# A change to a kernel

A Trainium2 kernel in raw Bass. Each change is traced through the code before it is run; then its result is given, and at the end why.

## The inputs

From the reference program:

~~~python
D_MODEL = 2048
BATCH = 1
SEQ = 256
DEPTH = 1
CHUNK = 64
EPS = 1e-6
ATTN_HEADS = 16
ATTN_KV_HEADS = 2
ATTN_HEAD_DIM = 64
ATTN_GROUP = ATTN_HEADS // ATTN_KV_HEADS
ATTN_WIDTH = ATTN_HEADS * ATTN_HEAD_DIM
ATTN_KV_WIDTH = ATTN_KV_HEADS * ATTN_HEAD_DIM
WINDOW = 128
WINDOW_CHUNKS = WINDOW // CHUNK
HG_WIDTH = D_MODEL - ATTN_WIDTH
HG_EXPAND = 128
HG_HEADS = HG_WIDTH // HG_EXPAND
HG_KEY_DIM = HG_EXPAND
HG_VAL_DIM = HG_WIDTH // HG_HEADS
HG_KEY_WIDTH = HG_HEADS * HG_KEY_DIM
D_MIX = ATTN_WIDTH + HG_WIDTH
D_FF = 5632
CONV_WIDTH = 3
SPLIT_SIZES = (ATTN_WIDTH, ATTN_KV_WIDTH, ATTN_KV_WIDTH, HG_KEY_WIDTH, HG_KEY_WIDTH, HG_WIDTH, HG_WIDTH)
SPLIT_POINTS = tuple(int(s) for s in np.cumsum(SPLIT_SIZES)[:-1])
D_IN_PROJ = int(sum(SPLIT_SIZES))
kernel_name = "hybrid_swa_hgrn2_convffn"
_drawn_inputs = setup_inputs
def setup_inputs(seed: int = 0) -> dict:
    key = jax.random.key(seed)
    ks = jax.random.split(key, 16)
    nrm = jax.random.normal
    return {
        "x": nrm(ks[0], (BATCH, SEQ, D_MODEL), jnp.float32),
        "attn_norm": 1.0 + 0.02 * nrm(ks[1], (DEPTH, D_MODEL), jnp.float32),
        "w_in": nrm(ks[2], (DEPTH, D_MODEL, D_IN_PROJ), jnp.float32) * D_MODEL ** -0.5,
        "q_norm": 1.0 + 0.02 * nrm(ks[3], (DEPTH, ATTN_HEAD_DIM), jnp.float32),
        "k_norm": 1.0 + 0.02 * nrm(ks[4], (DEPTH, ATTN_HEAD_DIM), jnp.float32),
        "attn_sinks": 0.5 * nrm(ks[5], (DEPTH, ATTN_HEADS), jnp.float32),
        "hg_lb_logits": 0.5 * nrm(ks[6], (DEPTH + 1, HG_KEY_WIDTH), jnp.float32),
        "hg_norm": 1.0 + 0.02 * nrm(ks[7], (DEPTH, HG_VAL_DIM), jnp.float32),
        "w_out": nrm(ks[8], (DEPTH, D_MIX, D_MODEL), jnp.float32) * D_MIX ** -0.5,
        "ffn_norm": 1.0 + 0.02 * nrm(ks[9], (DEPTH, D_MODEL), jnp.float32),
        "w_ffn_up": nrm(ks[10], (DEPTH, D_MODEL, 2 * D_FF), jnp.float32) * D_MODEL ** -0.5,
        "ffn_conv_w": nrm(ks[11], (DEPTH, CONV_WIDTH, 2 * D_FF), jnp.float32) * CONV_WIDTH ** -0.5,
        "ffn_conv_b": 0.01 * nrm(ks[12], (DEPTH, 2 * D_FF), jnp.float32),
        "w_ffn_down": nrm(ks[13], (DEPTH, D_FF, D_MODEL), jnp.float32) * D_FF ** -0.5,
    }
def setup_inputs(seed=0):
    import zlib
    import numpy as np
    out = dict(_drawn_inputs(seed))
    spreads = {}
    factors = {'attn_norm': 3.967,
     'q_norm': 8.0,
     'k_norm': 8.0,
     'attn_sinks': 8.0,
     'hg_norm': 6.236,
     'ffn_norm': 11.593,
     'ffn_conv_b': 24.499}
    for name, (base, spread) in spreads.items():
        noise = np.random.default_rng([zlib.crc32(name.encode()), seed]).standard_normal(out[name].shape)
        drawn = base * np.exp(spread * noise) if base else spread * noise
        out[name] = __import__('jax').numpy.asarray(drawn.astype(out[name].dtype))
    for name, factor in factors.items():
        out[name] = (out[name] * factor).astype(out[name].dtype)
    return out
~~~

## The kernel

This version passes the check below. Parts that the changes do not touch are left out, as marked.

~~~python
import concourse.bass as bass
from concourse import mybir
from contextlib import ExitStack
F32 = mybir.dt.float32
F32R = mybir.dt.float32r
I32 = mybir.dt.int32
ACT = mybir.ActivationFunctionType
ALU = mybir.AluOpType
AX = mybir.AxisListType.X
P = 128
D_MODEL, SEQ, CHUNK = 2048, 256, 64
EPS = 1e-6
HEADS, KV_HEADS, HEAD_DIM = 16, 2, 64
HG_HEADS, HG_DIM = 8, 128
# ... lines 15 to 17 left out
TT = SEQ // P
RING = 4
# ... lines 20 to 22 left out
GC = 256
GT = 512
Q_GROUPS = HEADS * HEAD_DIM // GC
PAIRS = HG_HEADS // 2
# ... lines 27 to 34 left out
NARROW = 32
NL = len(LEVELS)
HALF = P // 2
# ... lines 38 to 42 left out
Q_F0 = 1 + Q_GROUPS
# ... lines 44 to 57 left out
def hybrid_layer(nc, x, attn_norm, w_in, q_norm, k_norm, sinks, lb_logits, hg_norm, w_out,
                 ffn_norm, w_up, conv_w, conv_b, w_down, out):
    ctx = ExitStack()
    with ctx:
        def sb(name, shape, dt=F32):
            return ctx.enter_context(nc.sbuf_tensor(name, shape, dt))
        def sem(name):
            return ctx.enter_context(nc.semaphore(name))
# ... lines 66 to 76 left out
        head_mean = sb("head_mean", [P, P])
# ... lines 78 to 80 left out
        eps = sb("eps", [P, 1])
# ... lines 82 to 89 left out
        q_eps = sb("q_eps", [P, TT])
        q_scale = sb("q_scale", [P, 2, TT, 2])
        ss = sb("ss", [P, TT])
        ss_part = sb("ss_part", [P, TT, OUT_GROUPS])
        x_rms_row = sb("x_rms_row", [P, SEQ])
# ... lines 95 to 101 left out
        C_BIAS = N_SMALL
# ... lines 103 to 124 left out
        U = sb_at(place, "U", [P, 2, SEQ + 2])
# ... lines 126 to 131 left out
        QE = sb_at(place, "QE", [P, 2, SEQ])
# ... lines 133 to 135 left out
        SG = sb_at(place, "SG", [P, 2 * SEQ])
        SQ = sb_at(place, "SQ", [P, 2 * SEQ])
        RS = sb_at(place, "RS", [P, 2 * SEQ])
# ... lines 139 to 155 left out
        QN = sb_at(place, "QN", [P, 2, SEQ])
# ... lines 157 to 167 left out
        bank = [ctx.enter_context(nc.psum_tensor(f"bank{i}", [P, 512], F32)) for i in range(8)]
# ... lines 169 to 171 left out
        units_used = sem("units_used")
# ... lines 173 to 183 left out
        w_in_taken = sem("w_in_taken")
# ... lines 185 to 191 left out
        att_squared, att_mean, att_ln, att_rs, k_normed = (
            sem("att_squared"), sem("att_mean"), sem("att_ln"), sem("att_rs"), sem("k_normed"))
# ... lines 194 to 201 left out
        att_hi, att_lo = sem("att_hi"), sem("att_lo")
# ... lines 203 to 209 left out
        halves_copied, halves_added = sem("halves_copied"), sem("halves_added")
# ... lines 211 to 228 left out
        def pair_of(group):
            b = 2 * ((group + 1) % BANK_PAIRS)
            return bank[b], bank[b + 1]
# ... lines 232 to 244 stand in the diff
        IG_QUADS = [Q_F0 + 4 * j + c for j in range(PAIRS) for c in (2, 3)]
        OF_I, OF_G = slice(0, GC), slice(GC, 2 * GC)
        CROSS, WITHIN = slice(P, 2 * P), 2 * P
# ... lines 248 to 258 left out
        def _(sp):
# ... lines 260 to 282 left out
            sp.dma_start(sink[:, :], sinks.broadcast_to([P, HEADS])).then_inc(conv_loaded, 16)
            with sp.Fori(0, Q_GROUPS) as g:
# ... lines 285 to 292 left out
            load_channels(Q_F0, w_in_v, COL_HF)
            load_channels(Q_F0 + 1, w_in_v, COL_HQ)
            with sp.Fori(0, PAIRS - 1) as j:
                load_i_and_g(j * 4 + Q_F0 + 2, j)
                load_channels(j * 4 + Q_F0 + 4, w_in_v, j * GC + COL_HF + GC)
                load_channels(j * 4 + Q_F0 + 5, w_in_v, j * GC + COL_HQ + GC)
            load_i_and_g(Q_OUT - 2, PAIRS - 1)
# ... lines 300 to 312 left out
        def _(pool):
            pool.sem_inc(units_split, RING)
            pool.sem_inc(units_used, RING)
# ... lines 316 to 322 left out
            pool.memset(eps[:, :], EPS)
# ... lines 324 to 346 left out
            def make_penalty(n):
                pool.tensor_scalar(penalty[:, n % PENALTIES, :], dist[:, :], 2.0 ** (-8.0 * (n + 1) / HEADS), None,
                                   ALU.mult).then_inc(penalties_made, 1)
# ... lines 350 to 358 left out
        def _(act):
# ... lines 360 to 364 left out
            def make_hi(quad, i):
                act.wait_ge(loaded[i], loads_until(quad) * 16)
                act.wait_ge(units_used, quad * RING + i + 1)
                act.copy(w_hi[:, i, :], raw[:, i, :]).then_inc(units_hi, 1)
            def inverse_rms(t, n):
                act.activation(ss[:, t:t + 1], ss[:, t:t + 1], ACT.Ln, scale=1.0 / D_MODEL,
                               bias=eps[:, :]).then_inc(x_rms, 1)
# ... lines 372 to 398 left out
            act.copy(w_hi[:, 0, 0:HALF_UNIT], raw[:, 0, 0:HALF_UNIT]).then_inc(half_hi, 1)
            act.copy(w_hi[:, 0, HALF_UNIT:], raw[:, 0, HALF_UNIT:]).then_inc(units_hi, 1)
# ... lines 401 to 421 left out
            def spread_row(n):
                act.wait_ge(row_spread, n + 1)
                act.activation(x_rms_row[:, :], bank[6][:, 0:SEQ], ACT.Identity, scale=float(HG_DIM))\
                    .then_inc(row_made, 1)
# ... lines 426 to 432 stand in the diff
                if g:
# ... lines 434 to 440 stand in the diff
            act.wait_ge(w_in_taken, 1)
            act.activation(SQ[:, 0:SEQ], FE[:, 0, :], ACT.Square).then_inc(att_squared, 1)
            make_hi(2, 0)
            k_rms()
            act.wait_ge(v_transposed, 1)
# ... lines 446 to 451 stand in the diff
                if g >= 2:
                    act.wait_ge(p_scaled, (g - 2) * 4 + h + 1)
                act.activation(PR[:, h, 0:P], PR[:, h, 0:P], ACT.Exp, bias=top[:, h, 0:1],
                               accum_out=den[:, g % 2, 0, h:h + 1])
                act.activation(PR[:, h, P:KEYS], PR[:, h, P:KEYS], ACT.Exp, bias=top[:, h, 1:2],
                               accum_out=den[:, g % 2, 1, h:h + 1]).then_inc(exp_made, 1)
                act.activation(exp_sink[:, g % 2, :, h], top[:, h, :], ACT.Exp, bias=sink[:, n:n + 1])\
                    .then_inc(sink_made, 1)
            def copy_pt(g):
                if g >= 2:
                    act.wait_ge(pv_made, g - 1)
                for half in range(2):
                    act.wait_ge(p_transposed, g * 4 + half + 3)
                    act.copy(PT[:, g % 2, :, half, :, :].rearrange("p k a q -> p a k q"),
                             bank_p[half][:, :].rearrange("p (a k q) -> p a k q", a=2, k=2)).then_inc(pt_made, 1)
            def att_mix_hi(g):
                act.wait_ge(pv_made, g + 1)
                act.copy(mix[:, 2 * g:2 * g + 2, 0:SEQ], banks_o_att[g][:, :].rearrange("p (a t) -> p a t", a=2))\
                    .then_inc(att_hi, 1)
            def attention(g, quad):
                act.wait_ge(w_in_taken, quad)
                act.activation(SQ[:, :], QN[:, :, :].rearrange("p a t -> p (a t)"), ACT.Square)\
                    .then_inc(att_squared, 1)
                make_hi(quad + 1, 0)
                make_hi(quad + 1, 1)
# ... lines 477 to 490 stand in the diff
                act.wait_ge(w_in_taken, taken)
                act.activation(SG[:, :], src, ACT.Exp, scale=-1.0).then_inc(sg_exp, 1)
            def hg_mix_hi(j):
# ... lines 494 to 496 left out
                               ACT.Identity, scale=cols[:, HG_GAIN:HG_GAIN + 1]).then_inc(hg_hi, 1)
            def sigmoid_rest(n):
                act.wait_ge(sg_clamped, n + 1)
# ... lines 500 to 511 stand in the diff
                sigmoid_rest(j * 3)
                if attention_ends:
                    copy_pt(Q_GROUPS - 1)
                act.wait_ge(sg_made, j * 3 + 1)
                for h in range(2):
                    act.activation(FE[:, h, :], SG[:, h * SEQ:(h + 1) * SEQ], ACT.Identity,
                                   scale=one_lb[:, bass.ds(j * 2 + h, 1)],
                                   bias=lb[:, bass.ds(j * 2 + h, 1)]).then_inc(forget_scaled, 1)
                make_hi(quad + 1, 1)
                if attention_ends:
                    att_mix_hi(Q_GROUPS - 2)
                else:
                    hg_mix_hi(j - 1)
                act.wait_ge(forget_made, j + 1)
                act.activation(LF[:, :], FE[:, :, :].rearrange("p a t -> p (a t)"), ACT.Ln)\
                    .then_inc(log_made, 1)
# ... lines 528 to 535 stand in the diff
                act.activation(e, e, ACT.Exp).then_inc(decays_made, 1)
            def i_slot(j, quad):
                sigmoid_exp(Q_F0 + 2 * j + 2, QE[:, :, :].rearrange("p a t -> p (a t)"))
# ... lines 539 to 552 left out
            def f_slot_of_next(j, quad, last=False):
                act.wait_ge(units_used, (quad + 1) * RING)
# ... lines 555 to 559 left out
                for t in range(TT):
                    done = act.activation(SG[:, t * GC:(t + 1) * GC], bank_ig[j][t][:, OF_G], ACT.Exp,
# ... lines 562 to 567 left out
                for n in range(TT * 2):
                    done = act.activation(SQ[:, n * P:(n + 1) * P], bank_o[:, n * P:(n + 1) * P], ACT.Square,
# ... lines 570 to 572 left out
                act.activation(o_ss[:, :], o_ss[:, :], ACT.Ln, scale=1.0 / HG_DIM, bias=eps[:, :])\
                    .then_inc(o_ln, 1)
                act.wait_ge(o_ln, j + 1)
# ... lines 576 to 582 stand in the diff
                i_slot(j, j * 4 + Q_F0 + 2)
                g_slot(j, j * 4 + Q_F0 + 3)
                f_slot_of_next(j, j * 4 + Q_F0 + 4)
                q_slot(j + 1, j * 4 + Q_F0 + 5)
            i_slot(PAIRS - 1, Q_OUT - 2)
            g_slot(PAIRS - 1, Q_OUT - 1)
            f_slot_of_next(PAIRS - 1, Q_OUT, last=True)
            hg_mix_hi(PAIRS - 1)
            def second_norm(n):
# ... lines 592 to 596 left out
                for t in range(TT):
                    second_hi_round(n, t, (CHUNKS + n) * TT + t, bank[4 + t])
# ... lines 599 to 618 left out
            def last_tap(n, ab, g):
                act.wait_ge(groups_evacuated, n + BANK_PAIRS + G_UP + 1)
                for c in range(2):
                    col = g * 2 + ab * (N_CONV // 2) + c
                    act.activation(C[:, ab, c, :], U[:, c, 2:SEQ + 2], ACT.Identity,
                                   scale=cols[:, bass.ds(col + conv_col(2), 1)],
                                   bias=cols[:, bass.ds(col + C_BIAS, 1)]).then_inc(tap2, 1)
# ... lines 626 to 635 left out
            def b_work(g, quad):
# ... lines 637 to 641 left out
                act.copy(gated[:, bass.ds(g * 2, 2), 0:SEQ], C[:, 1, :, :]).then_inc(gated_hi, 1)
# ... lines 643 to 664 left out
        def _(dve):
# ... lines 666 to 669 left out
            def evacuate(group, n, units, dst):
                dve.wait_ge(units_used, units + RING)
                b0, b1 = pair_of(group)
                dve.tensor_reduce(dst[:, 0, :], b0[:, :].rearrange("p (h t) -> p t h", h=2), AX, ALU.add)
                dve.tensor_reduce(dst[:, 1, :], b1[:, :].rearrange("p (h t) -> p t h", h=2), AX, ALU.add)\
                    .then_inc(u_summed, 1)
                dve.wait_ge(u_summed, n + 1)
                dve.tensor_tensor(dst, dst, x_rms_row[:, :].rearrange("p (c t) -> p c t", c=1)
                                  .broadcast_to([P, 2, SEQ]), ALU.mult).then_inc(groups_evacuated, 1)
            def second_lo_round(k, t, n, out_b):
                dve.wait_ge(h_hi, n + 1)
                for i in range(4):
                    col = X_GAIN[1] + 4 * k + i
                    tokens = slice(t * P, (t + 1) * P)
                    last = dve.scalar_tensor_tensor(hs[:, 4 * k + i, SEQ + t * P:SEQ + (t + 1) * P],
                                                    out_b[:, i * P:(i + 1) * P], cols[:, col:col + 1],
                                                    hs[:, 4 * k + i, tokens].bitcast(F32),
                                                    ALU.mult, ALU.subtract)
                last.then_inc(h_lo, 1)
            def first_lo(n):
                dve.wait_ge(h_hi, n + 1)
                for i in range(2):
                    tile = 2 * n + i
                    last = dve.scalar_tensor_tensor(hs[:, tile, SEQ:2 * SEQ],
# ... lines 694 to 696 left out
                                                    ALU.mult, ALU.subtract)
                last.then_inc(h_lo, 1)
            def take(quad, src, dst):
                dve.wait_ge(units_used, (quad + 2) * RING)
                dve.tensor_tensor(dst, src[:, :].rearrange("p (a t) -> p a t", a=2),
# ... lines 702 to 718 stand in the diff
            last.then_inc(banks_cleared, 1)
            dve.memset(head_mean[:, :], 0.0).then_inc(mean_cleared, 1)
            dve.wait_ge(mean_cleared, 1)
            for h in range(2):
                s = slice(h * HEAD_DIM, (h + 1) * HEAD_DIM)
                dve.memset(head_mean[s, s], 1.0 / HEAD_DIM)
            dve.wait_ge(rows_transposed, 1)
            dve.tensor_copy(cols[:, 0:KT], bank[0][:, 0:KT]).then_inc(cols_made, 1)
# ... lines 727 to 744 left out
            dve.scalar_tensor_tensor(dist[:, 0:P], far, -1.0, far, ALU.mult, ALU.min).then_inc(dist_made, 1)
            dve.scalar_tensor_tensor(dist[second, P:KEYS], far[second], -1.0, far[second], ALU.mult, ALU.min)
            dve.wait_ge(dist_made, 2)
            dve.scalar_tensor_tensor(dist[first, P:KEYS], later, -1.0, later, ALU.mult, ALU.min)\
# ... lines 749 to 759 left out
            dve.tensor_scalar(q_eps[:, :], ss[:, :], EPS / D_MODEL, EPS * EPS, ALU.mult, ALU.add).then_inc(x_summed, 1)
            dve.wait_ge(cols_made, 2)
            l0, l1 = cols[:, LB:LB + HG_HEADS], cols[:, LB + HG_HEADS:LB + 2 * HG_HEADS]
            dve.scalar_tensor_tensor(qk_gain[:, :], cols[:, Q_GAIN:Q_GAIN + 1], HEAD_DIM ** -0.5,
                                     cols[:, K_GAIN:K_GAIN + 1], ALU.mult, ALU.mult)
            dve.tensor_scalar(neg_sink[:, :], sink[:, :], -1.0, None, ALU.mult)
# ... lines 766 to 774 left out
            dve.tensor_tensor(lb[:, :], lb_t[:, 1, :], lb_t[:, 0, :], ALU.mult).then_inc(param_step, 1)
            dve.wait_ge(param_step, 5)
            dve.tensor_scalar(one_lb[:, :], lb[:, :], -1.0, 1.0, ALU.mult, ALU.add).then_inc(params_made, 1)
# ... lines 778 to 780 left out
            take(0, bank[0], FE[:, :, :])
# ... lines 782 to 784 left out
            dve.scalar_tensor_tensor(QN[:, 0, :], FE[:, 0, :], qk_gain[:, :], RS[:, 0:SEQ],
                                     ALU.mult, ALU.mult).then_inc(k_normed, 1)
            dve.wait_ge(k_normed, 1)
            for g in range(KV_HEADS):
                for half in range(2):
# ... lines 790 to 796 stand in the diff
                first = g * 4 + 2 * pair
                dve.wait_ge(scores_made, g * 4 + 4)
                dve.wait_ge(att_rs, g + 2)
                for half in range(2):
                    h, n = 2 * pair + half, first + half
# ... lines 802 to 804 left out
                    for t in range(TT):
                        k = slice(t * P, (t + 1) * P)
                        last = dve.scalar_tensor_tensor(PR[:, h, k],
                                                        bank_s[half][:, pair * KEYS + t * P:pair * KEYS + (t + 1) * P],
                                                        q_scale[:, pair, t, half:half + 1],
                                                        penalty[:, n % PENALTIES, k], ALU.mult, ALU.add)
# ... lines 811 to 814 left out
                tops = top[:, 2 * pair:2 * pair + 2, :]
                dve.tensor_reduce(tops, PR[:, 2 * pair:2 * pair + 2, :].rearrange("p h (t k) -> p h t k", t=TT),
                                  AX, ALU.max).then_inc(max_made, 1)
                dve.wait_ge(max_made, g * 2 + pair + 1)
                dve.scalar_tensor_tensor(tops, tops, -1.0,
                                         neg_sink[:, first:first + 2].rearrange("p (h t) -> p h t", t=1)
                                         .broadcast_to([P, 2, TT]), ALU.mult, ALU.min).then_inc(top_made, 1)
            def scale_p(g, pair):
                n = g * 2 + pair
                d = den[:, g % 2, :, 2 * pair:2 * pair + 2]
                dve.wait_ge(sink_made, g * 4 + 2 * pair + 2)
                dve.tensor_tensor(d, d, exp_sink[:, g % 2, :, 2 * pair:2 * pair + 2], ALU.add)\
                    .then_inc(den_summed, 1)
                dve.wait_ge(den_summed, n + 1)
                dve.reciprocal(d, d).then_inc(den_inverted, 1)
                dve.wait_ge(den_inverted, n + 1)
                for h in (2 * pair, 2 * pair + 1):
                    p = PR[:, h, :].rearrange("p (t k) -> p t k", t=TT)
                    dve.tensor_tensor(p, p, den[:, g % 2, :, h:h + 1].broadcast_to([P, TT, P]), ALU.mult)\
                        .then_inc(p_scaled, 1)
            def att_mix_lo(g):
                dve.wait_ge(att_hi, g + 1)
                dve.tensor_tensor(mix[:, 2 * g:2 * g + 2, SEQ:2 * SEQ],
                                  banks_o_att[g][:, :].rearrange("p (a t) -> p a t", a=2),
# ... lines 839 to 858 stand in the diff
            def hg_mix_lo(j):
                dve.wait_ge(hg_hi, j + 1)
                rows_of = slice(2 * j + KT // 2, 2 * j + 2 + KT // 2)
                dve.scalar_tensor_tensor(mix[:, rows_of, SEQ:2 * SEQ],
                                         bank_o[:, :].rearrange("p (a t) -> p a t", a=2),
                                         cols[:, HG_GAIN:HG_GAIN + 1], mix[:, rows_of, 0:SEQ].bitcast(F32),
                                         ALU.mult, ALU.subtract).then_inc(hg_lo, 1)
            def clamp(n):
                dve.wait_ge(sg_exp, n + 1)
                dve.tensor_scalar(SG[:, :], SG[:, :], EXP_MAX, None, ALU.min).then_inc(sg_clamped, 1)
            def left_exponents(l):
                w = (LEVELS + [P])[l]
                b_left, _ = halves(B[:, :], w)
                r = b_left[:, :, w - 1:w].broadcast_to([P, SEQ // w, w])
                return dve.tensor_tensor(E[:, l, 0, :].rearrange("p (n w) -> p n w", w=w), r, b_left,
                                         ALU.subtract)
            def right_exponents(l):
                w = LEVELS[l]
                b_left, b_right = halves(B[:, :], w)
                r = b_left[:, :, w - 1:w].broadcast_to([P, SEQ // w, w])
                return dve.tensor_tensor(E[:, l, 1, :].rearrange("p (n w) -> p n w", w=w), b_right, r,
                                         ALU.subtract)
            def scale_k(l):
# ... lines 882 to 884 left out
                return dve.tensor_tensor(x_left, k_left, E[:, l, 0, :].rearrange("p (n w) -> p n w", w=w),
                                         ALU.mult)
            def scale_q(l):
                w = (LEVELS + [P])[l]
                _, q_right = halves(QE[:, :, :].rearrange("p a t -> p (a t)"), w)
# ... lines 890 to 898 stand in the diff
                fe = FE[:, :, :].rearrange("p a t -> p (a t)")
                dve.tensor_scalar(fe, fe, FORGET_MIN, None, ALU.max).then_inc(forget_made, 1)
                dve.wait_ge(forget_made, j + 1)
                dve.tensor_scalar(K[:, :, :].rearrange("p a t -> p (a t)"), fe, -1.0, 1.0,
                                  ALU.mult, ALU.add).then_inc(k_made, 1)
                make_lo(quad + 1, 1)
                if attention_ends:
                    att_mix_lo(Q_GROUPS - 2)
# ... lines 907 to 910 left out
                dve.tensor_tensor_scan(B[:, :], tile_start[:, :], LF[:, :], 0.0, ALU.mult, ALU.add)\
# ... lines 912 to 914 left out
                for l in range(4):
                    left_exponents(l)
                    last = right_exponents(l)
# ... lines 918 to 926 stand in the diff
                dve.tensor_tensor(centre, in_blocks[:, :, 1:2], in_blocks[:, :, 2:3], ALU.add)\
                    .then_inc(centre_made, 1)
                for l in range(4, NL):
# ... lines 930 to 933 left out
                dve.scalar_tensor_tensor(QB[:, :].rearrange("p (n w) -> p n w", w=BLOCK), in_blocks, 2.0,
                                         centre.broadcast_to([P, 2 * SEQ // BLOCK, BLOCK]),
                                         ALU.mult, ALU.subtract).then_inc(exponents_made, 1)
            def i_slot(j, quad):
# ... lines 938 to 944 left out
                q = QE[:, :, :].rearrange("p a t -> p (a t)")
                dve.tensor_tensor(q, q, SG[:, :], ALU.mult).then_inc(silu_q, 1)
# ... lines 947 to 950 left out
                dve.tensor_tensor(E[:, NL, 0, :].rearrange("p (h t) -> p h t", h=2), K[:, :, 0:P],
                                  E[:, NL, 0, :].rearrange("p (h t) -> p h t", h=2), ALU.mult)
                dve.tensor_tensor(KB[:, :], K[:, :, :].rearrange("p a t -> p (a t)"), KB[:, :], ALU.mult)
# ... lines 954 to 957 left out
                dve.tensor_tensor(QB[:, :], q, QB[:, :], ALU.mult).then_inc(q_scaled, 1)
                make_lo(quad + 1, 3)
            def gather_scores(j, h):
# ... lines 961 to 963 left out
                banks = bank_scores[h]
                b, at = level_columns(NL - 1)
                for t in range(TT):
                    last = dve.tensor_copy(ST[0:HALF, h, t, HALF:P],
                                           banks[b][COLUMN_TILES[t], at + t * HALF:at + (t + 1) * HALF])
                last.then_inc(st_written, 1)
                dve.tensor_copy(ST[:, h, TT, :], banks[1][:, CROSS])
                for l, w in enumerate(MASKED_LEVELS):
# ... lines 972 to 975 left out
                    dve.copy_predicated(
# ... lines 977 to 979 left out
                        banks[b][:, at:at + P].rearrange("p (n w) -> p n w", w=w)).then_inc(st_written, 1)
                dve.wait_ge(st_written, (n + 1) * NL)
                dve.sem_inc(st_turn, 1)
                dve.copy_predicated(st, block_mask[:, :, :].rearrange("p t c -> p (t c)").bitcast(I32),
                                    banks[1][:, WITHIN:WITHIN + TT * P]).then_inc(st_made, 1)
# ... lines 985 to 991 left out
            def f_slot_of_next(j, quad, last=False):
# ... lines 993 to 995 left out
                for t in range(TT):
                    last_of = dve.scalar_tensor_tensor(GE[:, t, :], bank_ig[j][t][:, OF_G], ss[:, t:t + 1],
                                                       SG[:, t * GC:(t + 1) * GC], ALU.mult, ALU.mult)
# ... lines 999 to 1002 left out
                for t in range(TT):
                    for h in range(2):
                        n = t * 2 + h
                        last_of = dve.scalar_tensor_tensor(OG[:, t, h, :], bank_o[:, n * P:(n + 1) * P],
                                                           o_ss[:, n:n + 1], GE[:, t, h * P:(h + 1) * P],
                                                           ALU.mult, ALU.mult)
# ... lines 1009 to 1015 stand in the diff
                i_slot(j, j * 4 + Q_F0 + 2)
                g_slot(j, j * 4 + Q_F0 + 3)
                f_slot_of_next(j, j * 4 + Q_F0 + 4)
                q_slot(j + 1, j * 4 + Q_F0 + 5)
            i_slot(PAIRS - 1, Q_OUT - 2)
            g_slot(PAIRS - 1, Q_OUT - 1)
            f_slot_of_next(PAIRS - 1, Q_OUT, last=True)
            hg_mix_lo(PAIRS - 1)
            def add_to_x(group, units, n):
                dve.wait_ge(units_used, units + RING)
# ... lines 1026 to 1029 left out
            def second_norm(n):
                for t in range(TT):
                    second_lo_round(n, t, (CHUNKS + n) * TT + t, bank[4 + t])
# ... lines 1033 to 1051 left out
            def taps(n, ab, g, quad):
                dst = U[:, :, 2:SEQ + 2]
                evacuate(G_UP + ab, n, (n + Q_UP + 1) * RING, dst)
                make_lo(quad, 0)
                for tap, before, after in ((1, tap2, tap1), (0, tap1, tap0)):
                    for c in range(2):
                        col = g * 2 + ab * (N_CONV // 2) + c + conv_col(tap)
                        dve.wait_ge(before, n * 2 + c + 1)
                        dve.scalar_tensor_tensor(C[:, ab, c, :], U[:, c, tap:tap + SEQ],
                                                 cols[:, bass.ds(col, 1)], C[:, ab, c, :],
                                                 ALU.mult, ALU.add).then_inc(after, 1)
# ... lines 1063 to 1067 left out
            def b_work(g, quad):
# ... lines 1069 to 1073 left out
                dve.tensor_tensor(b, a, b, ALU.mult).then_inc(ab_made, 1)
# ... lines 1075 to 1092 left out
            for t in range(TT):
                if t == 0:
                    dve.wait_ge(first_tile_done, OUT_GROUPS)
                else:
                    dve.wait_ge(units_used, Q_DOWN * RING + OUT_GROUPS * DOWN_UNITS + RING)
# ... lines 1098 to 1100 left out
        def _(pe):
            def transpose(dst, src, n=P):
                return pe.transpose(dst, src, ident[0:n, 0:n])
# ... lines 1104 to 1121 left out
            def unit_channels(quad, i, banks):
                pe.wait_ge(units_split, quad * RING + i + 1 + RING)
                def high(first, final):
                    for k in range(4):
                        for b in range(2):
                            c = slice(k * GC + b * P, k * GC + (b + 1) * P)
                            m = pe.matmul(banks[b][:, :], w_hi[:, i, c], hs[:, 4 * i + k, :],
                                          start=(first and k == 0), stop=(final and k == 3))
                    return m
                def low(first, final):
                    for k in range(4):
                        for b in range(2):
                            c = slice(k * GC + b * P, k * GC + (b + 1) * P)
                            m = pe.matmul(banks[b][:, 0:SEQ], w_lo[:, i, c], hs[:, 4 * i + k, 0:SEQ],
                                          start=(first and k == 0), stop=(final and k == 3))
                    return m
                if i % 2 == 0:
                    high(i == 0, False)
                    last = low(False, False)
                else:
                    low(False, False)
                    last = high(False, i == RING - 1)
                last.then_inc(units_used, 1)
            def k_tile_w_in(i, tile, k, dst):
                x_hi, x_lo = hs[:, tile, 0:SEQ], hs[:, tile, SEQ:2 * SEQ]
                for b in range(2):
                    c = slice(k * GC + b * P, k * GC + (b + 1) * P)
                    o = dst[:, b * SEQ:(b + 1) * SEQ]
# ... lines 1150 to 1155 left out
            def unit_w_in(quad, i, dst):
                pe.wait_ge(units_split, quad * RING + i + 1 + RING)
                for k in range(4):
                    last = k_tile_w_in(i, 4 * i + k, k, dst)
                last.then_inc(units_used, 1)
            def unit_tokens(quad, i, group, src, k0, k_all, signal_first_tile=False):
                pe.wait_ge(units_split, quad * RING + i + 1 + RING)
                banks = pair_of(group)
                for t in range(TT):
                    for k in range(2):
                        hi, lo = w_hi[:, i, k * GT:(k + 1) * GT], w_lo[:, i, k * GT:(k + 1) * GT]
                        x_hi = src[:, k0 + k, t * P:(t + 1) * P]
                        x_lo = src[:, k0 + k, SEQ + t * P:SEQ + (t + 1) * P]
                        pe.matmul(banks[t][:, :], x_hi, hi, start=(k0 + k == 0), stop=False)
                        pe.matmul(banks[t][:, :], x_hi, lo, start=False, stop=False)
                        last = pe.matmul(banks[t][:, :], x_lo, hi, start=False, stop=(k0 + k == k_all - 1))
                    if t == 0 and signal_first_tile:
                        last.then_inc(first_tile_done, 1)
                last.then_inc(units_used, 1)
# ... lines 1175 to 1179 left out
            transpose(bank[0][:, 0:KT], rows[0:KT, 0, :], KT).then_inc(rows_transposed, 1)
# ... lines 1181 to 1187 left out
            def first_unit(i):
                for k in range(4):
# ... lines 1190 to 1199 left out
                    last = k_tile_w_in(i, 4 * i + k, k, bank[0])
                last.then_inc(units_used, 1)
# ... lines 1202 to 1215 left out
                        last = transpose(bank_rows[:, at:at + N_CONV], rows[0:N_CONV, 1 + c, :], N_CONV)
                    last.then_inc(rows_transposed, 1)
            def spread_rms(n):
# ... lines 1219 to 1235 stand in the diff
                pe.wait_ge(kz_made, 4)
                if g:
                    pe.wait_ge(biased, g * 4)
                rows_of = [slice(half * HEAD_DIM, (half + 1) * HEAD_DIM) for half in range(2)]
                for pair in range(2):
                    for t in range(TT):
                        at = pair * KEYS + t * P
                        for half in range(2):
                            r = rows_of[half]
                            for c in range(2):
                                queries = slice(t * P + c * CHUNK, t * P + (c + 1) * CHUNK)
                                first_key = (CHUNK + c * CHUNK) if t else 0
                                last = pe.matmul(bank_s[half][c * CHUNK:(c + 1) * CHUNK, at:at + P],
                                                 QN[r, pair, queries],
# ... lines 1250 to 1253 left out
            def mean_of_queries(g):
                pe.wait_ge(att_squared, g + 2)
                pe.wait_ge(att_ln, g + 1)
                one_column_a_head = head_mean[:, :].rearrange("p (b d) -> p b d", b=2)[:, :, 0:1]
                for pair in range(2):
# ... lines 1259 to 1265 stand in the diff
                if g:
                    pe.wait_ge(pt_made, 2 * g)
                for h in range(4):
                    at = (h // 2) * KEYS
                    pe.wait_ge(p_scaled, g * 4 + h + 1)
                    transpose(bank_p[h % 2][:, at:at + P], PR[:, h, 0:P])
# ... lines 1272 to 1279 stand in the diff
                c = slice(kv * HEAD_DIM, (kv + 1) * HEAD_DIM)
                o = [banks_o_att[g][half * HEAD_DIM:(half + 1) * HEAD_DIM, :]
                     .rearrange("p (a t q) -> p a t q", a=2, t=TT) for half in range(2)]
                for half in range(2):
                    pe.matmul(o[half][:, :, 0, :], vt[:, 0, c], PT[:, g % 2, 0, half, :, :], start=True, stop=True)
                for part in range(2):
                    q = slice(part * CHUNK, (part + 1) * CHUNK)
                    for half in range(2):
                        last = pe.matmul(o[half][:, :, 1, q], vt[:, 1 + part, c], PT[:, g % 2, 1, half, :, q],
# ... lines 1289 to 1298 stand in the diff
                    pe.wait_ge(vt_made, 1)
                mean_of_queries(g)
# ... lines 1301 to 1308 stand in the diff
                pe.wait_ge(units_split, quad * RING + i + 1 + RING)
                for t in range(TT):
                    for k in range(2):
# ... lines 1312 to 1318 left out
                last.then_inc(units_used, 1)
            def q_slot(j, quad):
                pe.wait_ge(silu_g, j)
                for i in range(RING):
                    unit_channels(quad, i, banks_q[j])
                    if i == 0:
                        turn_output(j - 1)
            def i_slot(j, quad):
                pe.wait_ge(w_in_taken, Q_F0 + 2 * j + 1)
                for i in range(RING):
                    unit_i_and_g(quad, i, j, i)
            def head_scores():
# ... lines 1331 to 1334 left out
                for h in range(2):
                    for t in range(TT):
                        token, right = h * SEQ + t * P, (h * TT + t) * HALF
                        b, at = level_columns(NL - 1)
                        at += t * HALF
                        pe.matmul(bank_scores[h][b][COLUMN_TILES[t], at:at + HALF],
                                  XK[:, NL - 1, token:token + HALF],
                                  E[:, NL - 1, 1, right:right + HALF], start=True, stop=True)
                for l in reversed(range(NL - 1)):
                    b, at_l = level_columns(l)
                    for h in range(2):
                        for t in range(TT):
                            token, right = h * SEQ + t * P, (h * TT + t) * HALF
                            at = at_l + t * HALF
                            for s in COLUMN_TILES if 2 * LEVELS[l] > NARROW else NARROW_TILES:
                                q = slice(s.start // 2, s.stop // 2)
                                pe.matmul(bank_scores[h][b][s, at + q.start:at + q.stop],
                                          XK[:, l, token + s.start:token + s.stop],
                                          E[:, l, 1, right + q.start:right + q.stop], start=True, stop=True)
                for h in range(2):
                    for t in range(TT):
                        token, at = h * SEQ + t * P, WITHIN + t * P
                        for s in NARROW_TILES:
                            last = pe.matmul(bank_scores[h][1][s, at + s.start:at + s.stop],
                                             KB[:, token + s.start:token + s.stop],
                                             QB[:, token + s.start:token + s.stop], start=True, stop=True)
                    last.then_inc(levels_made, 1)
            def g_slot(j, quad):
# ... lines 1363 to 1368 left out
                else:
                    pe.wait_ge(att_lo, Q_GROUPS)
# ... lines 1371 to 1388 left out
            def f_slot_of_next(j, quad):
                pe.wait_ge(w_in_taken, Q_F0 + 2 * j + 2)
                for i in range(RING):
                    unit_channels(quad, i, banks_f[j + 1])
# ... lines 1393 to 1405 stand in the diff
                f_slot_of_next(j, j * 4 + Q_F0 + 4)
                q_slot(j + 1, j * 4 + Q_F0 + 5)
            i_slot(PAIRS - 1, Q_OUT - 2)
            g_slot(PAIRS - 1, Q_OUT - 1)
            pe.wait_ge(att_lo, Q_GROUPS)
            pe.wait_ge(st_made, 2 * PAIRS - 1 + FREE)
            for n in range(OUT_GROUPS):
                pe.wait_ge(groups_evacuated, G_OUT + n + 1)
                for u in range(KT // 2):
# ... lines 1415 to 1417 left out
                    if n == 0 and u == 1:
                        output(PAIRS - 1)
                    if n == 0 and u == 3:
                        turn_output(PAIRS - 1)
# ... lines 1422 to 1424 left out
            for i in range(RING):
                pe.wait_ge(h_lo, (CHUNKS + i + 1) * TT)
                unit_channels(Q_UP, i, pair_of(G_UP))
# ... lines 1428 to 1430 left out
            for i in range(RING):
                unit_channels(Q_UP + 1, i, pair_of(G_UP + 1))
                if i == 0:
                    spread_rms(1)
            with pe.Fori(1, UP_GROUPS) as g:
                for ab in range(2):
                    pe.wait_ge(groups_evacuated, g * 2 + ab + G_UP + 1)
                    for i in range(RING):
                        unit_channels(g * 2 + ab + Q_UP, i, pair_of(G_UP + ab))
# ... lines 1440 to 1469 left out
~~~

## The check

Each version is built for the chip and then run in the instruction-level simulator with its race detector on. The run must end, and the outputs must be finite and agree with the reference within bounds. A version can fail by a data race, a semaphore race, a deadlock, NaN or inf, wrong values, a read of memory that it has not written, or a refusal by the build. The simulator fills memory that was never written with NaN and refuses most reads of bytes that still belong to an earlier tile. The race detector takes semaphore waits and drains, with what follows from them, as order. Queue order serves between TensorE's matmuls and transposes, except in the row-tile case below; on another engine it does not order a compute instruction's write after an earlier compute instruction's read, whatever the distance. It also counts as data races, when nothing orders them, two engines on one PSUM bank and 32-partition quadrant, reads included; two matmuls from different row tiles of one tiling mode into one bank and quadrant; and two Pool instructions in which different Q7 cores both read or both write the same 16 partitions, the cores being counted from each operand's start partition. A wait on an engine's compute instruction covers its earlier compute instructions. Most reads of SBUF or PSUM bytes last written under another tensor's name are refused, padding included.

## Change 1, to the kernel above

~~~diff
--- before.py
+++ after.py
@@ -232,13 +232,15 @@
         bank_x = [bank[4], bank[5], bank[6], bank[7], bank[1], bank[2], bank[3], bank[4]]
         X_BANKS = 7
         bank_rows = bank[5]
-        bank_s, bank_p, bank_m = bank[2:4], bank[4:6], bank[7]
-        banks_o_att = [bank[6], bank[6], bank[2], bank[3]]
-        head_means = bank_m[:, 0:8].rearrange("p (a t b) -> p a t b", a=2, t=TT)
+        bank_s, bank_p = bank[2:4], bank[4:6]
         low_banks, high_banks = [bank[0], bank[6]], [bank[1], bank[7]]
-        bank_q0 = bank[0]
+        banks_att = [high_banks if quad % 2 else low_banks for quad in range(Q_F0 + 1)]
+        banks_o_att = [banks_att[3][0], banks_att[4][0], bank_s[0], bank_s[1]]
+        bank_k_mean = bank[6]
+        head_means = [banks_att[g + 1][1][:, 0:8].rearrange("p (a t b) -> p a t b", a=2, t=TT)
+                      for g in range(Q_GROUPS)]
         banks_f = [None] + [low_banks if j % 2 else high_banks for j in range(1, PAIRS)]
-        banks_q = [None] + [high_banks if j % 2 else low_banks for j in range(1, PAIRS)]
+        banks_q = [high_banks if j % 2 else low_banks for j in range(PAIRS)]
         bank_ig = [high_banks] + banks_f[1:]
         bank_scores = [bank[2:4], bank[4:6]]
         bank_o = bank[4]
@@ -426,7 +428,7 @@
             spread_row(0)
             def k_rms():
                 act.wait_ge(att_mean, 1)
-                act.activation(RS[:, 0:SEQ], bank_m[:, 0:SEQ], ACT.Ln, bias=eps[:, :]).then_inc(att_ln, 1)
+                act.activation(RS[:, 0:SEQ], bank_k_mean[:, 0:SEQ], ACT.Ln, bias=eps[:, :]).then_inc(att_ln, 1)
                 act.wait_ge(att_ln, 1)
                 act.activation(RS[:, 0:SEQ], RS[:, 0:SEQ], ACT.Exp, scale=-0.5).then_inc(att_rs, 1)
             def scale_of_queries(g):
@@ -434,7 +436,7 @@
                     act.wait_ge(biased, g * 4)
                 act.wait_ge(att_mean, g + 2)
                 for t in range(TT):
-                    last = act.activation(q_scale[:, :, t, :], head_means[:, :, t, :], ACT.Ln, bias=q_eps[:, t:t + 1])
+                    last = act.activation(q_scale[:, :, t, :], head_means[g][:, :, t, :], ACT.Ln, bias=q_eps[:, t:t + 1])
                 last.then_inc(att_ln, 1)
                 act.wait_ge(att_ln, g + 2)
                 act.activation(q_scale[:, :, :, :], q_scale[:, :, :, :], ACT.Exp, scale=-0.5).then_inc(att_rs, 1)
@@ -446,6 +448,16 @@
             act.copy(vt[:, :, :].rearrange("p t c -> p (t c)"), bank_p[0][:, 0:3 * P]).then_inc(vt_made, 1)
             for i in range(1, RING):
                 make_hi(2, i)
+            def copy_halves(quad, n, banks):
+                act.wait_ge(units_used, (quad + 2) * RING)
+                if n == 0:
+                    act.wait_ge(k_normed, 1)
+                elif n <= Q_GROUPS:
+                    act.wait_ge(w_in_taken, n + 1)
+                else:
+                    act.wait_ge(halves_added, n - Q_GROUPS)
+                for b in range(2):
+                    act.copy(RS[:, b * SEQ:(b + 1) * SEQ], banks[b][:, SEQ:2 * SEQ]).then_inc(halves_copied, 1)
             def exponentials(g, h):
                 n = g * 4 + h
                 act.wait_ge(top_made, n // 2 + 1)
@@ -477,14 +489,16 @@
                 scale_of_queries(g)
                 if g:
                     copy_pt(g - 1)
+                if g >= 2:
+                    att_mix_hi(g - 2)
                 exponentials(g, 0)
                 exponentials(g, 1)
-                if g >= 2:
-                    att_mix_hi(g - 2)
                 make_hi(quad + 1, 2)
                 exponentials(g, 2)
                 exponentials(g, 3)
+                copy_halves(quad, g + 1, banks_att[quad])
                 make_hi(quad + 1, 3)
+            copy_halves(1, 0, banks_att[1])
             for g in range(Q_GROUPS):
                 attention(g, g + 2)
             def sigmoid_exp(taken, src):
@@ -500,12 +514,6 @@
                 act.activation(SG[:, :], SG[:, :], ACT.Ln, bias=1.0).then_inc(sg_ln, 1)
                 act.wait_ge(sg_ln, n + 1)
                 act.activation(SG[:, :], SG[:, :], ACT.Exp, scale=-1.0).then_inc(sg_made, 1)
-            def copy_halves(quad, n, banks):
-                act.wait_ge(units_used, (quad + 2) * RING)
-                if n:
-                    act.wait_ge(halves_added, n)
-                for b in range(2):
-                    act.copy(RS[:, b * SEQ:(b + 1) * SEQ], banks[b][:, SEQ:2 * SEQ]).then_inc(halves_copied, 1)
             def q_slot(j, quad, attention_ends=False):
                 sigmoid_exp(Q_F0 + 2 * j + 1, SG[:, :])
                 make_hi(quad + 1, 0)
@@ -528,8 +536,7 @@
                 make_hi(quad + 1, 2)
                 if attention_ends:
                     att_mix_hi(Q_GROUPS - 1)
-                else:
-                    copy_halves(quad, 2 * j - 1, banks_q[j])
+                copy_halves(quad, Q_GROUPS + 2 * j + 1, banks_q[j])
                 make_hi(quad + 1, 3)
                 act.wait_ge(exponents_made, j * 2 + 1)
                 e = E[:, 0:4, :, :]
@@ -576,7 +583,7 @@
                 act.activation(o_ss[:, :], o_ss[:, :], ACT.Exp, scale=-0.5).then_inc(o_rs, 1)
                 make_hi(quad + 1, 2)
                 if not last:
-                    copy_halves(quad, 2 * j, banks_f[j + 1])
+                    copy_halves(quad, Q_GROUPS + 2 * j + 2, banks_f[j + 1])
                 make_hi(quad + 1, 3)
             q_slot(0, Q_F0 + 1, attention_ends=True)
             for j in range(PAIRS - 1):
@@ -702,17 +709,16 @@
                                   x_rms_row[:, :].rearrange("p (a t) -> p a t", a=1).broadcast_to([P, 2, SEQ]),
                                   ALU.mult).then_inc(w_in_taken, 1)
             def take_halves(n, banks, dst):
+                add_halves(n, banks, dst).then_inc(halves_added, 1)
+                dve.wait_ge(halves_added, n - Q_GROUPS + 1)
+                dve.tensor_tensor(dst, dst,
+                                  x_rms_row[:, :].rearrange("p (a t) -> p a t", a=1).broadcast_to([P, 2, SEQ]),
+                                  ALU.mult).then_inc(w_in_taken, 1)
+            def add_halves(n, banks, dst):
                 for b in range(2):
                     dve.wait_ge(halves_copied, 2 * n + b + 1)
                     last = dve.tensor_tensor(dst[:, b, :], banks[b][:, 0:SEQ], RS[:, b * SEQ:(b + 1) * SEQ], ALU.add)
-                last.then_inc(halves_added, 1)
-                dve.wait_ge(halves_added, n + 1)
-                dve.tensor_tensor(dst, dst,
-                                  x_rms_row[:, :].rearrange("p (a t) -> p a t", a=1).broadcast_to([P, 2, SEQ]),
-                                  ALU.mult).then_inc(w_in_taken, 1)
-            def take_q(quad, src):
-                dve.wait_ge(units_used, (quad + 2) * RING)
-                dve.tensor_copy(QN[:, :, :], src[:, :].rearrange("p (a t) -> p a t", a=2)).then_inc(w_in_taken, 1)
+                return last
             dve.memset(all_mean[:, :], 1.0 / HG_DIM).then_inc(all_mean_made, 1)
             for b in (2, 3):
                 last = dve.memset(bank[b][:, KEYS:], 0.0)
@@ -790,7 +796,7 @@
                     dve.tensor_copy(kz[half * HEAD_DIM:(half + 1) * HEAD_DIM, 2 * g + half, :],
                                     QN[g * HEAD_DIM:(g + 1) * HEAD_DIM, 0, :]).then_inc(kz_made, 1)
             dve.wait_ge(kz_made, 4)
-            take_q(1, bank[1])
+            add_halves(0, banks_att[1], QN).then_inc(w_in_taken, 1)
             for i in range(1, RING):
                 make_lo(2, i)
             def bias_and_max(g, pair):
@@ -839,20 +845,19 @@
                                   mix[:, 2 * g:2 * g + 2, 0:SEQ].bitcast(F32), ALU.subtract)\
                     .then_inc(att_lo, 1)
             def attention(g, quad):
-                if g:
-                    scale_p(g - 1, 0)
-                    scale_p(g - 1, 1)
                 make_lo(quad + 1, 0)
+                if g >= 2:
+                    att_mix_lo(g - 2)
                 bias_and_max(g, 0)
                 make_lo(quad + 1, 1)
                 bias_and_max(g, 1)
-                if g >= 2:
-                    att_mix_lo(g - 2)
                 make_lo(quad + 1, 2)
+                scale_p(g, 0)
                 if g < Q_GROUPS - 1:
-                    take_q(quad, bank[quad % 2])
+                    add_halves(g + 1, banks_att[quad], QN).then_inc(w_in_taken, 1)
                 else:
-                    take(quad, bank[quad % 2], SG[:, :].rearrange("p (a t) -> p a t", a=2))
+                    take_halves(Q_GROUPS, banks_att[quad], SG[:, :].rearrange("p (a t) -> p a t", a=2))
+                scale_p(g, 1)
                 make_lo(quad + 1, 3)
             for g in range(Q_GROUPS):
                 attention(g, g + 2)
@@ -890,9 +895,6 @@
                 e = E[:, l, 1, :].rearrange("p (n w) -> p n w", w=w)
                 return dve.tensor_tensor(e, q_right, e, ALU.mult)
             def q_slot(j, quad, attention_ends=False):
-                if attention_ends:
-                    scale_p(Q_GROUPS - 1, 0)
-                    scale_p(Q_GROUPS - 1, 1)
                 clamp(j * 3)
                 make_lo(quad + 1, 0)
                 dve.wait_ge(forget_scaled, j * 2 + 2)
@@ -918,9 +920,7 @@
                 last.then_inc(exponents_made, 1)
                 if attention_ends:
                     att_mix_lo(Q_GROUPS - 1)
-                    take(quad, bank_q0, QE[:, :, :])
-                else:
-                    take_halves(2 * j - 1, banks_q[j], QE[:, :, :])
+                take_halves(Q_GROUPS + 2 * j + 1, banks_q[j], QE[:, :, :])
                 make_lo(quad + 1, 3)
                 in_blocks = B[:, :].rearrange("p (n w) -> p n w", w=BLOCK)
                 centre = twice_centre[:, :].rearrange("p (n w) -> p n w", w=1)
@@ -1009,7 +1009,7 @@
                 last_of.then_inc(o_gated, 1)
                 make_lo(quad + 1, 2)
                 if not last:
-                    take_halves(2 * j, banks_f[j + 1], SG[:, :].rearrange("p (a t) -> p a t", a=2))
+                    take_halves(Q_GROUPS + 2 * j + 2, banks_f[j + 1], SG[:, :].rearrange("p (a t) -> p a t", a=2))
                 make_lo(quad + 1, 3)
             q_slot(0, Q_F0 + 1, attention_ends=True)
             for j in range(PAIRS - 1):
@@ -1219,17 +1219,17 @@
                 pe.wait_ge(x_diag, (n + 1) * TT)
                 pe.matmul(bank[6][:, 0:SEQ], all_mean[:, :], rms_diag[:, :, :].rearrange("p t c -> p (t c)"),
                           start=True, stop=True).then_inc(row_spread, 1)
-            unit_w_in(1, 0, bank[1])
-            unit_w_in(1, 1, bank[1])
+            unit_channels(1, 0, banks_att[1])
+            unit_channels(1, 1, banks_att[1])
             spread_rms(0)
-            unit_w_in(1, 2, bank[1])
+            unit_channels(1, 2, banks_att[1])
             pe.wait_ge(att_squared, 1)
-            pe.matmul(bank[7][:, 0:SEQ], head_mean[:, :], SQ[:, 0:SEQ], start=True, stop=True)\
+            pe.matmul(bank_k_mean[:, 0:SEQ], head_mean[:, :], SQ[:, 0:SEQ], start=True, stop=True)\
                 .then_inc(att_mean, 1)
             transpose(bank_p[0][:, 0:P], FE[:, 1, 0:P])
             transpose(bank_p[0][:, P:2 * P], FE[:, 1, CHUNK:P + CHUNK])
             transpose(bank_p[0][:, 2 * P:3 * P], FE[:, 1, P:SEQ]).then_inc(v_transposed, 1)
-            unit_w_in(1, 3, bank[1])
+            unit_channels(1, 3, banks_att[1])
             def scores(g):
                 kv = g // (Q_GROUPS // KV_HEADS)
                 pe.wait_ge(w_in_taken, g + 2)
@@ -1259,7 +1259,7 @@
                     for t in range(TT):
                         for s in NARROW_TILES:
                             token = pair * SEQ + t * P + s.start
-                            last = pe.matmul(head_means[s, pair, t, :], SQ[:, token:token + NARROW],
+                            last = pe.matmul(head_means[g][s, pair, t, :], SQ[:, token:token + NARROW],
                                              one_column_a_head, start=True, stop=True)
                 last.then_inc(att_mean, 1)
             def turn_p(g):
@@ -1272,8 +1272,6 @@
                     transpose(bank_p[h % 2][:, at + P:at + KEYS], PR[:, h, P:KEYS]).then_inc(p_transposed, 1)
             def times_v(g):
                 pe.wait_ge(pt_made, 2 * g + 2)
-                if g == 1:
-                    pe.wait_ge(att_lo, 1)
                 if g >= 2:
                     pe.wait_ge(biased, HEADS)
                 kv = g // (Q_GROUPS // KV_HEADS)
@@ -1289,10 +1287,13 @@
                                          start=True, stop=True)
                 last.then_inc(pv_made, 1)
             def attention(g, quad):
-                dst = bank[quad % 2]
+                dst = banks_att[quad]
                 pe.wait_ge(w_in_taken, quad - 1)
-                unit_w_in(quad, 0, dst)
-                unit_w_in(quad, 1, dst)
+                pe.wait_ge(att_ln, g + 1)
+                if g == 3:
+                    pe.wait_ge(att_lo, 1)
+                unit_channels(quad, 0, dst)
+                unit_channels(quad, 1, dst)
                 if g:
                     turn_p(g - 1)
                 else:
@@ -1301,8 +1302,8 @@
                 if g >= 2:
                     times_v(g - 2)
                 scores(g)
-                unit_w_in(quad, 2, dst)
-                unit_w_in(quad, 3, dst)
+                unit_channels(quad, 2, dst)
+                unit_channels(quad, 3, dst)
             for g in range(Q_GROUPS):
                 attention(g, g + 2)
             def unit_i_and_g(quad, i, j, u):
@@ -1393,13 +1394,15 @@
                     if i == 1:
                         output(j)
             pe.wait_ge(w_in_taken, Q_F0)
-            unit_w_in(Q_F0 + 1, 0, bank_q0)
-            unit_w_in(Q_F0 + 1, 1, bank_q0)
+            pe.wait_ge(att_ln, Q_GROUPS + 1)
+            pe.wait_ge(att_lo, 2)
+            unit_channels(Q_F0 + 1, 0, banks_q[0])
+            unit_channels(Q_F0 + 1, 1, banks_q[0])
             turn_p(Q_GROUPS - 1)
             times_v(Q_GROUPS - 2)
-            unit_w_in(Q_F0 + 1, 2, bank_q0)
+            unit_channels(Q_F0 + 1, 2, banks_q[0])
             times_v(Q_GROUPS - 1)
-            unit_w_in(Q_F0 + 1, 3, bank_q0)
+            unit_channels(Q_F0 + 1, 3, banks_q[0])
             for j in range(PAIRS - 1):
                 i_slot(j, j * 4 + Q_F0 + 2)
                 g_slot(j, j * 4 + Q_F0 + 3)
~~~

### Trace

1. The diff by hunk.
- Bank table: `bank_m` and `bank_q0` go. `banks_att`, `bank_k_mean` (bank 6) and a per-group `head_means` list come. `banks_o_att` and `banks_q[0]` change.
- ACT `k_rms` and `scale_of_queries` read the new places.
- ACT `copy_halves` moves up with new waits on `k_normed`, `w_in_taken` and `halves_added`, and is called for n = 0..4. `att_mix_hi(g-2)` moves before the exponentials.
- ACT q and f slots: n shifts by `Q_GROUPS + 2`.
- DVE: `take_q` goes. `add_halves` comes. `take_halves` waits for `n - Q_GROUPS + 1`.
- DVE attention: `scale_p(g, ...)` moves from group g+1 into group g, and `att_mix_lo` moves earlier.
- PE: quads 1..6 use `unit_channels`. Waits on `att_ln` and `att_lo` are added, and the `g == 1` wait in `times_v` goes.

2. Bank numbers. `Q_GROUPS` = 1024/256 = 4 and `Q_F0` = 5. `banks_att` has entries 0..5: quads 1, 3, 5 use [1,7] and quads 2, 4 use [0,6]. Quad 6 uses `banks_q[0]` = [0,6]. `banks_o_att` = 1, 0, 2, 3. Means for g = 0..3 lie in banks 7, 6, 7, 6. No index leaves the lists.

3. Does `unit_channels` give the same product? High matmuls write 512 columns: w_hi·x_hi, then w_hi·x_lo. Low ones add w_lo·x_hi to columns 0:256. Start is set only at i = 0, k = 0, once per bank. The sum of the halves is what `unit_w_in` accumulated. `add_halves` takes one PSUM and one SBUF input, which is legal on VectorE, and writes QN without the rms factor, as `take_q` did. `take_halves` still multiplies by the row.

4. First writes to banks 1 and 7 by quad 1. Bank 7 was `bank_x[3]`. Quad 0's four units read every hs tile, lo half included, so the waits ahead of them on the in-order PE cover DVE's lo rounds that read bank 7. The exact wait lines are left out, but tiles 6 and 7 cannot be multiplied correctly without them.

5. Bank 6. `spread_rms(0)` writes it and ACT `spread_row(0)` reads it. The K mean overwrites it after `pe.wait_ge(att_squared, 1)`, an increment that stands after `spread_row` on ACT and so covers it. Quad 2 then writes banks 0 and 6 after `w_in_taken` 1 (bank 0 taken) and `att_ln` 1 (K mean read). Ordered.

6. Can a mean overwrite unread halves? Mean(0) goes to bank 7 after `att_squared` 2. That Square follows `w_in_taken` 2, which is `add_halves(0)`, which itself waited for both copies. Mean(1) in bank 6 needs `att_squared` 3, hence `w_in_taken` 3, quad 2 taken. Mean(3) needs 5, quad 4 taken. In each case the open accumulation is in the other pair (quad 3 or 5 in [1,7] beside bank 6), so `start=True` clears no live bits. The Trainium skill's PSUM page says such a clear spans the whole bank for the written quadrants.

7. Are the means read before the next quad? Quad 3 (g = 1) writes bank 7 after `att_ln` 2, which is `scale_of_queries(0)`. Quad 4 waits 3, quad 5 waits 4, quad 6 waits `Q_GROUPS + 1` = 5. Each matches the previous mean in that bank.

8. With the `g == 1` wait gone, is the attention output overwritten? `times_v(0)` writes bank 1 in PE group 2, after mean(2) waited for `att_squared` 4, so quad 3 is taken. `times_v(1)` writes bank 0 after `att_squared` 5, so quad 4 is taken. They no longer share a bank. Quad 5 reuses bank 1 after `att_lo` 1, quad 6 reuses bank 0 after `att_lo` 2. Outputs 2 and 3 keep the `biased` 16 wait for banks 2 and 3. The removed wait protected only the old sharing.

9. RS reuse. n = 0 waits `k_normed` 1, the DVE read of RS. n = 1..4 wait `w_in_taken` 2, 3, 4, 5, which are the adds of n = 0..3. n = 5 waits `halves_added` 1, incremented by the add of n = 4. Then n = 6 waits 2, n = 7 waits 3. `take_halves` waits 1, 2, 3 likewise. `halves_copied` reaches 2n + 2 after each, matching `2 * n + b + 1`. DVE reads bank b only after ACT finished copying bank b, so no two readers share a bank. RS's placement lines are left out, but RS keeps its name and allocation.

10. QN reuse. `add_halves(g+1)` follows `bias_and_max(g)`, whose waits `scores_made` 4g+4 and `att_rs` g+2 cover the PE reads and ACT's Square. For n = 0, `kz_made` 4 covers the copies out of QN. Closed.

11. Moved `scale_p`. It follows both pairs of `bias_and_max(g)` and waits `sink_made` 4g+2, then 4g+4. Of DVE's work in group g, ACT's first two exponentials need only `top_made` from pair 0. ACT then does `make_hi(quad+1, 2)` before DVE needs it for `make_lo(quad+1, 2)`. Pair 1's exponentials precede `copy_halves`, so `add_halves` receives its copies, and `scale_p(g, 1)` finds its sinks. The next `bias_and_max` still follows both scalings on DVE, and waits keep the order of top, PR and den: the `sink_made` waits cover ACT's reads, its `p_transposed` waits cover the scaled PR, since PE waits `p_scaled` before it transposes, and `p_scaled` covers den reuse.

12. Does the early `att_mix` wait in a circle? In group 2, DVE waits `att_hi` 1, ACT waits `pv_made` 1, PE must pass units (4,0) and (4,1), turn_p(1), mean(2). Those splits and `p_scaled` 8 came in DVE group 1, and ACT's Square and pt copy precede this wait. PE group 3's `att_lo` 1 comes from DVE group 2 without any group 3 work. In group 3, `times_v(1)` precedes units (5,2) and (5,3), so `att_lo` 2 arrives before quad 6. No cycle.

13. Start-up and tail. Copy n = 0 waits `units_used` 12. Quad 1's last unit needs nothing after `add_halves(0)`, and PE needs `make_lo(2, 1)` only for quad 2. In the q slot, `att_mix_hi(3)` precedes copy n = 5. PE issues `times_v(3)` and unit (6,3) after pt copy 3, so `units_used` 32 arrives. `i_slot(0)` writes [1,7] after `w_in_taken` 6 (quad 5), and f of pair 1 writes [0,6] after 7 (quad 6). Both fit.

14. The riskiest new access is the reuse of banks 0, 1, 6 and 7 for outputs and means between quads. `att_lo`, `att_ln` and the Square behind `w_in_taken` close it. The traced counts match and no fault appears. What remains is the left-out lines, chiefly the x-phase waits and the placement of RS. The forecast is a pass.

Verdict before the run: it passes the check (chance of passing: 86 in 100).

### Result

The version passed the check. It also gave the right result on a Trainium2 chip.

## Why change 1 passed

A near version failed with a data race:

~~~text
PsumBankConflict: PSUM bank conflict (core 0): PE WRITE(bank6) and the earlier Activation READ(bank6) both use PSUM bank 6, partitions 0-31, and nothing orders them: the earlier instruction is Activation instruction #43 and engine PE is only synchronized with Activation instructions through #42.
Prior Instruction I-1089 : ACT Activation wait:S[att_mean]>=1 out=[dt.float32@RS_63_set:[[512, 128], [1, 256]]] in=[dt.float32@bank6_set:[[512, 128], [1, 256]], dt.float32@eps_set:[[1, 128], [1, 1]], 1, 0] func=ActivationFunctionType.Ln  update:S[att_ln]++1
[cut]
~~~

From that version to this one:

~~~diff
--- before.py
+++ after.py
@@ -1290,6 +1290,5 @@
                 dst = banks_att[quad]
                 pe.wait_ge(w_in_taken, quad - 1)
-                if g >= 1:
-                    pe.wait_ge(att_ln, g + 1)
+                pe.wait_ge(att_ln, g + 1)
                 if g == 3:
                     pe.wait_ge(att_lo, 1)
~~~

The easiest place to break is bank 6 before group 0. `bank_k_mean = bank[6]` holds the K mean, `k_rms` reads it on ACT, and quad 2's `banks_att[2]` is `low_banks`, banks 0 and 6. `unit_channels(2, 0, dst)` therefore writes bank 6 soon after. `pe.wait_ge(w_in_taken, quad - 1)` asks only for 1, DVE's `take(0, bank[0], ...)`, and says nothing of ACT's Ln. PE also issues the mean itself, but issuing it does not show that ACT has read it. `pe.wait_ge(att_ln, g + 1)`, here 1, closes this: `att_ln` rises on that Ln.

The near version had the wait only under `if g >= 1:`. Its message names instruction I-1089, the Ln on `bank6` that updates `att_ln`, ACT #43, with PE synchronized only through #42. The PE write's text is cut; likely it is the first matmul of `unit_channels(2, 0, ...)` into bank 6.

For later groups the same wait asks for 2, 3 and 4, which covers `head_means` in banks 7, 6 and 7, and the q slot asks for 5. `att_lo` 1 and 2 protect the attention outputs in banks 1 and 0. The rule is the check's and the message's: two engines on one bank and quadrant need an order, reads included. The Trainium skill's PSUM page says the same of the chip.

The trace in hindsight. The forecast was right. Step 5 decided it, with "`att_ln` 1 (K mean read)" ahead of quad 2's write to bank 6, the very order the near version lacked. Recounted: the means lie in banks 7, 6, 7, 6; the `att_ln` waits run 1, 2, 3, 4, 5; `units_used` reaches 12 after quad 1 and 32 after quad 6. Step 4 leaned on left-out x-phase lines for bank 7, step 3 on the left-out lines of `k_tile_w_in`, and step 9 on the placement of RS. The pass settles these doubts for the simulator, and the chip's right result bears out the values there.

To carry over. When a PSUM result moves into a bank that a later matmul group will fill, check that the first group too waits on the reading engine's semaphore, or on one raised after a wait for that read, since a wait on another engine's take of the partner bank does not by itself cover that read.
